# A change to a kernel

A Trainium2 kernel in Tile. Each change is traced through the code before it is run; then its result is given, and at the end why.

## The inputs

From the reference program:

~~~python
D_MODEL = 1024
BATCH = 1
SEQ = 512
DEPTH = 1
GRID_W = 64
CTX_LEN = 256
CHUNK = 64
HG_HEADS = 8
HG_DK = 128
HG_DV = 128
HG_WIDTH = HG_HEADS * HG_DK
MA_INNER = 2 * D_MODEL
MA_HEAD_DIM = 64
MA_HEADS = MA_INNER // MA_HEAD_DIM
MA_GROUPS = 8
MA_STATE = 128
MA_CONV = 5
MA_XB = MA_INNER + MA_GROUPS * MA_STATE
MA_XBC = MA_XB + MA_GROUPS * MA_STATE
PEER_HEADS = 8
PEER_NKEYS = 128
PEER_EXPERTS = PEER_NKEYS * PEER_NKEYS
PEER_TOPK = 16
PEER_DKEY = 256
PEER_BLOCK = 128
DN_ALPHA = (2.0 * DEPTH) ** 0.25
DN_BETA = (8.0 * DEPTH) ** -0.25
LN_EPS = 1e-6
STATE_SIZES = (HG_WIDTH, HG_WIDTH, HG_WIDTH, MA_XB, MA_HEADS, MA_HEADS)
READ_SIZES = (HG_WIDTH, HG_WIDTH, MA_GROUPS * MA_STATE, MA_INNER, D_MODEL, D_MODEL)
STATE_DIM = sum(STATE_SIZES)
IN_DIM = STATE_DIM + sum(READ_SIZES)
kernel_name = 'hybrid_hgrn2_ssd_peer_dit_block'
_first_inputs = setup_inputs
_narrow_inputs = setup_inputs
~~~

The reference program's inputs, by name, type and shape:

~~~text
x: float32 [1, 512, 1024]
c: float32 [1, 1024]
ctx: float32 [1, 256, 1024]
c_ctx: float32 [1024]
w_ada: float32 [1, 1024, 6144]
b_ada: float32 [1, 6144]
w_in: float32 [1, 1024, 13376]
hg_lb_logits: float32 [2, 2, 1024]
hg_norm_w: float32 [1, 128]
ma_conv_w: float32 [1, 4096, 5]
ma_conv_b: float32 [1, 4096]
ma_dt_bias: float32 [1, 2, 32]
ma_a_log: float32 [1, 2, 32]
ma_d: float32 [1, 32]
ma_norm_w: float32 [1, 2048]
w_branch_a: float32 [1, 1024, 1024]
w_branch_b: float32 [1, 2048, 1024]
w_out: float32 [1, 1024, 1024]
ln1_g: float32 [1, 1024]
ln1_b: float32 [1, 1024]
peer_wq: float32 [1, 1024, 2048]
peer_subkeys: float32 [1, 8, 2, 128, 128]
peer_u: float32 [1, 16384, 1024]
peer_v: float32 [1, 16384, 1024]
ln2_g: float32 [1, 1024]
ln2_b: float32 [1, 1024]
~~~

## The kernel

This version passes the check below. Parts that the changes do not touch are left out, as marked.

~~~python
import itertools
import math
from contextlib import ExitStack
import numpy as np
import concourse.bass as bass
import concourse.tile as tile
from concourse import mybir
F32 = mybir.dt.float32
F32R = mybir.dt.float32r
BF = mybir.dt.bfloat16
U8 = mybir.dt.uint8
I32 = mybir.dt.int32
# ... lines 13 to 18 left out
P = 128
D = 1024
KD = 8
T = 512
TT = 4
TC = 256
TA = T + TC
HEADS = 8
# ... lines 27 to 39 stand in the diff
    cols = []
    for h in range(HEADS):
        cols += [O_FF + h * P, O_FB + h * P, O_IV + h * P, O_Q + h * P, O_OG + h * P]
    for g in range(GROUPS):
# ... lines 44 to 47 left out
def constants():
    i = np.arange(P)
    a = i[:, None]
    b = i[None, :]
    f = np.float32
    cst = [np.eye(P), a <= b, a >= b, a > b, a < b, np.ones((P, P)), np.broadcast_to(i.astype(f)[None, :], (P, P))]
    return np.ascontiguousarray(np.concatenate([np.asarray(x).astype(f) for x in cst], 1))
C_ID, C_LE, C_GE, C_GT, C_LT, C_ONE, C_IOTA = range(7)
class K:
# ... lines 57 to 59 left out
    def pool(self, name, bufs=1, space=None):
# ... lines 61 to 65 left out
    def setup(self):
        nc, a = self.nc, self.a
        self.cp = self.pool("consts")
        self.st = nc.gpsimd
        self.wp = self.pool("weights")
        self.dram = self.pool("dram", space=DRAM)
        self.pp_cm = self.tc.tile_pool(name="psum", bufs=1, space=PSUM)
        self.pp = self.pp_cm.__enter__()
        cst = self.cp.tile([P, 7, P], F32, name="cst")
# ... lines 75 to 78 left out
        self.ones_r = self.cp.tile([P, P], F32R, name="ones_r")
        nc.vector.tensor_copy(self.ones_r, self.ones)
        self.eps = self.cp.tile([P, 1], F32, name="eps")
# ... lines 82 to 84 left out
    def split(self, hi, lo, src):
        nc = self.nc
        return (nc.scalar.activation(hi, src, AF.Copy),
                nc.vector.tensor_tensor(lo, src, hi.bitcast(F32), op=ALU.subtract))
    def weights(self, src):
        return self.weights_split(*self.weights_load(src))
    def weights_load(self, src):
        w = self.wp.tile([P, KD, P], F32, name="w_raw", bufs=3)
        return w, self.nc.sync.dma_start(w, src)
# ... lines 94 to 100 stand in the diff
        wh, wl = wts
        for k in ks:
            h, l = (xh[k][:, sl], xl[k][:, sl]) if isinstance(xh, list) else (xh[:, k, sl], xl[:, k, sl])
            nc.tensor.matmul(ps, lhsT=wh[:, k], rhs=h, start=first and k == ks[0], stop=False)
            nc.tensor.matmul(ps, lhsT=wh[:, k], rhs=l, start=False, stop=False)
            nc.tensor.matmul(ps, lhsT=wl[:, k], rhs=h, start=False, stop=last and k == ks[-1])
    def ada_setup(self):
        nc, a, cp = self.nc, self.a, self.cp
        cc = cp.tile([P, 2, KD], F32, name="cc")
        nc.sync.dma_start(cc, a["cc"])
        nc.scalar.activation(cc, cc, AF.Silu)
        self.cl = cp.tile([P, KD, 32], F32, name="cl")
        for i in range(2):
            nc.vector.tensor_copy(self.cl[:, :, 16 * i:16 * i + 16], cc[:, i].unsqueeze(2).to_broadcast([P, KD, 16]))
        self.bada = cp.tile([P, 48], F32, name="bada")
# ... lines 116 to 120 left out
    def ada_cols(self, blk, row):
        nc = self.nc
        tp = self.ps().rearrange("p (a b c d) -> p a b c d", a=4, b=4, c=2)
        for q in range(4):
            nc.tensor.transpose(tp[:, q].rearrange("p a b c -> p (a b c)"), row[:, q * P:(q + 1) * P], self.ident)
        md = self.cp.tile([P, 2, 4, 4], F32, name=f"mod{blk}")
# ... lines 127 to 130 left out
    def ada_rest(self):
        nc, a = self.nc, self.a
        for blk in (1, 2):
# ... lines 134 to 136 left out
                    w = self.wp.tile([P, D], F32, name="w_raw", bufs=3)
# ... lines 138 to 140 left out
            row = self.cp.tile([P, 512], F32, name=f"ada_row{blk}")
# ... lines 142 to 159 left out
    def ps(self, tag="wk", bufs=6):
        return self.pp.tile([P, 512], F32, name=tag, bufs=bufs)
# ... lines 162 to 167 left out
        for sl in (slice(0, T), slice(T, TA))[:2 if with_ctx else 1]:
            pt = self.ps("mm", 2)[:, :sl.stop - sl.start]
            self.mm3(pt, wts, self.uh, self.ul, sl)
            yield pt
    def tmp(self):
        return self.tpool.tile([P, T], F32, name="tmp", bufs=7)
    def silu_ps(self, dst, ps, n=T):
# ... lines 175 to 177 left out
        nc.scalar.activation(h, ps, AF.Copy, scale=0.5)
        nc.scalar.activation(t, ps, AF.Tanh, scale=0.5)
# ... lines 180 to 192 left out
        nc.scalar.activation(r, ps, AF.Ln, bias=self.eps, scale=1.0 / n)
        nc.scalar.activation(r, r, AF.Exp, scale=-0.5)
        return r
    def hgrn(self):
        nc, a = self.nc, self.a
        with self.tc.tile_pool(name="o", bufs=1, side="right", reuse_waits="tile") as op:
# ... lines 199 to 210 left out
                pa = self.ps("mm", 2)
# ... lines 212 to 215 left out
    def hgrn_heads(self):
        nc, a = self.nc, self.a
        with self.tc.tile_pool(name="hg", bufs=1, reuse_waits="tile") as hp:
# ... lines 219 to 231 left out
            nc.scalar.activation(e, e, AF.Exp)
# ... lines 233 to 239 left out
            cur, before = {}, iter(())
            for _ in self.hgrn_inputs(hp, 0, fm, fa, cur):
                pass
            for h in range(HEADS):
                nxt = {}
                scan = self.hgrn_scan(hp, h, mask, hw, cur)
                if h + 1 < HEADS:
                    plan = zip(HPLAN, self.hgrn_inputs(hp, h + 1, fm, fa, nxt))
                else:
                    self.dt_proj()
                    plan = zip(HLAST, self.gate_b)
# ... lines 251 to 256 stand in the diff
    def hgrn_inputs(self, hp, h, fm, fa, res):
        nc = self.nc
        V, A = nc.vector, nc.scalar
        mul = ALU.mult
        F = hp.tile([P, 2, TA], F32, name="hg_F", bufs=2)
        Kk = hp.tile([P, 2, TA], F32, name="hg_K", bufs=2)
        for d in range(2):
            for n, p in enumerate(self.proj(5 * h + d, True)):
                A.activation(F[:, d, :TC] if n else F[:, d, TC:], p, AF.Tanh, scale=0.5)
                if n == 0:
                    yield
            V.tensor_scalar(F[:, d], F[:, d], fm[:, d, h:h + 1], fa[:, d, h:h + 1], op0=mul, op1=ALU.add)
            V.tensor_scalar(Kk[:, d], F[:, d], -1.0, 1.0, op0=mul, op1=ALU.add)
            yield
        vT = hp.tile([P, TA], F32, name="hg_vT")
        for n, p in enumerate(self.proj(5 * h + 2, True)):
            A.activation(vT[:, :TC] if n else vT[:, TC:], p, AF.Copy)
            if n == 0:
                yield
        v = hp.tile([P, 6, P], F32, name="hg_v", bufs=2)
        for i0, n in ((0, 2), (2, 4)):
# ... lines 278 to 280 left out
            A.activation(v[:, i0:i0 + n], tp[:, :n], AF.Copy)
        yield
# ... lines 283 to 289 left out
    def hgrn_scan(self, hp, h, mask, hw, inputs):
        nc = self.nc
        V, A = nc.vector, nc.scalar
        mul = ALU.mult
# ... lines 294 to 301 left out
        ps = self.ps().rearrange("p (a b) -> p a b", b=P)
# ... lines 303 to 308 left out
        cur, off = F, 0
        for lv in range(9):
# ... lines 311 to 356 left out
            cur, off = nxt, off + nb // 2
# ... lines 358 to 366 left out
        sp = self.ps().rearrange("p (a b) -> p a b", b=P)
# ... lines 368 to 379 left out
        yield
        pr = next(sums)
        r = self.rstd_ps(pr, P)
        o = self.tmp()
        V.tensor_tensor(o, po, r, op=mul)
        V.scalar_tensor_tensor(o, o, hw, sog, op0=mul, op1=mul)
        self.split(self.oh[h], self.ol[h], o)
    def dt_proj(self):
# ... lines 388 to 390 left out
        w = self.wp.tile([P, KD, 64], F32, name="w_raw", bufs=3)
        nc.sync.dma_start(w, a["w_dt"])
        wh = self.wp.tile([P, KD, 64], F32R, name="w_hi", bufs=2)
        wl = self.wp.tile([P, KD, 64], F32R, name="w_lo", bufs=2)
        self.split(wh, wl, w)
        pt, pc = self.ps("mm", 2)[:64], self.ps("mm", 2)[:64, :TC]
        self.mm3(pt, (wh, wl), self.uh, self.ul, slice(0, T))
        self.mm3(pc, (wh, wl), self.uh, self.ul, slice(T, TA))
# ... lines 399 to 401 left out
        nc.scalar.activation(x[:, :TC], pc, AF.Identity, bias=self.dt_col[:, 0:1])
    def dt_stage(self):
        nc, a = self.nc, self.a
        V, A = nc.vector, nc.scalar
# ... lines 406 to 411 stand in the diff
        with self.tc.tile_pool(name="dt", bufs=1, reuse_waits="tile") as dp:
            col, x = self.dt_col, self.dt_x
            ea = dp.tile([64, 1], F32, name="dt_a")
            A.activation(ea, col[:, 1:2], AF.Exp)
            def t_(nm, dt=F32):
                return dp.tile([64, TA], dt, name="dt_" + nm)
            e, s, y, dt, dA = t_("e"), t_("s"), t_("y"), t_("dt"), t_("dA")
            A.activation(e, x, AF.Abs)
            A.activation(e, e, AF.Exp, scale=-1.0)
# ... lines 421 to 436 left out
            V.copy_predicated(lnd, small, x)
            dtt = dp.tile([P, 6, 64], F32, name="dt_tok")
            dAt = [dp.tile([P, 6, 64], F32, name=f"dA_tok{d}") for d in range(2)]
            for src in (dt, dA):
# ... lines 441 to 443 left out
                if src is dt:
                    A.activation(dtt, tp, AF.Copy)
                else:
                    for d in range(2):
                        V.memset(dAt[d], 0.0)
                        A.activation(dAt[d].rearrange("p c (g d h) -> p (c g) d h", d=2, h=4)[:, :, d],
                                     tp.rearrange("p c (g d h) -> p (c g) d h", d=2, h=4)[:, :, d], AF.Copy)
# ... lines 451 to 455 left out
            A.activation(l.rearrange("p (c t) -> p c t", t=P), lp, AF.Copy)
            self.split(self.l_hl[0], self.l_hl[1], l)
            bias = s[:, :T]
            V.tensor_tensor(bias, lnd[:, TC:], l, op=ALU.subtract)
            b_hl = [dp.tile([64, T], F32R, name=f"b_hl{i}") for i in range(2)]
            self.split(b_hl[0], b_hl[1], bias)
            for i in range(2):
                self.dma_r(self.b_scr[i], b_hl[i])
            wp_ = self.ps()[:, :384].rearrange("p (c n) -> p c n", n=64)
            for c in range(6):
                for d in range(2):
# ... lines 467 to 472 stand in the diff
            tp = tp.rearrange("p (c g d h) -> p c g d h", c=6, g=8, d=2)
            A.activation(self.est[:, :, 0].rearrange("p c (g h) -> p c g h", h=4), tp[:, :5, :, 0], AF.Exp)
            for st, c in enumerate((1, 0, 5, 4, 3)):
                A.activation(self.est[:, st, 1].rearrange("p (g h) -> p g h", h=4), tp[:, c, :, 1], AF.Exp)
            self.dump("dt", dt)
            self.dump("wgt", self.wgt)
    def ssd(self):
        nc, a = self.nc, self.a
        V = nc.vector
        with self.tc.tile_pool(name="ssd", bufs=1, reuse_waits="tile") as sp:
            cw = sp.tile([P, 32, 6], F32, name="cw")
            nc.sync.dma_start(cw, a["conv"])
            V.tensor_scalar(cw, cw, 0.5, None, op0=ALU.mult)
            nw = sp.tile([P, 2, 16], F32, name="ma_nw")
            nc.sync.dma_start(nw, a["ma_cols"])
            LH = [sp.tile([24, 8, P], F32R, name=f"LH{i}") for i in range(2)]
            RH = [sp.tile([24, T], F32R, name=f"RH{i}") for i in range(2)]
            ES = sp.tile([24, 4, P], F32R, name="ES")
            for q in range(4):
                st = self.tmp()[:24]
                nc.sync.dma_start(st, a["ssd_sel"][:, q * T:(q + 1) * T])
                if q < 2:
                    dst = [LH[i][:, 4 * q:4 * q + 4].rearrange("p a b -> p (a b)") for i in range(2)]
                else:
# ... lines 497 to 506 stand in the diff
                V.memset(pads[i], 0.0)
                V.memset(padc[i], 0.0)
            self.yz = self.dram.tile([16, P, T], F32, name="yz_scr")
            cnt = [0]
            def conv(idx, ch, dst, with_ctx):
# ... lines 512 to 514 left out
                for n, p in enumerate(self.proj(idx, with_ctx)):
                    tok = n == 0
                    if tok:
                        nc.scalar.activation(pd[:, :, 2:10].rearrange("p w r -> p r w"),
                                             p.rearrange("p (r w) -> p r w", r=8), AF.Copy)
                    else:
                        nc.scalar.activation(pcx[:, 2:2 + TC], p, AF.Copy)
# ... lines 522 to 525 left out
                    ac = part(self.tmp())
# ... lines 527 to 529 left out
                    th = part(self.tmp())
                    nc.scalar.activation(th, ac, AF.Tanh)
                    V.scalar_tensor_tensor(part(dst[:, -T:] if tok else dst), th, 1.0, ac, op0=ALU.add, op1=ALU.mult)
                    yield
            gates = itertools.chain(self.gates_a(), self.gate_b)
            cur, before = {}, iter(())
            for _ in self.ssd_inputs(sp, 0, conv, cur):
# ... lines 537 to 543 stand in the diff
                    plan = zip(LAST, gates)
# ... lines 545 to 550 stand in the diff
        self.yz_cm = self.tc.tile_pool(name="yz", bufs=1, side="right", reuse_waits="tile")
        yzp = self.yz_cm.__enter__()
        self.yzt = [[yzp.tile([P, KD, T], F32R, name=f"yz{i}{j}") for j in range(2)] for i in range(2)]
        def load_yz(k):
            w = self.wp.tile([P, 2, T], F32, name="w_raw", bufs=3)
            nc.sync.dma_start(w, self.yz[k:k + 2].rearrange("k p t -> p k t"))
            self.split(*(y[k // 8][:, k % 8:k % 8 + 2] for y in self.yzt), w)
        k = 0
        for _ in gates:
# ... lines 560 to 565 left out
    def gates_a(self):
        nc = self.nc
        for j in range(8):
            y = self.tmp()
            nc.sync.dma_start(y, self.ya[j])
            t = self.tmp()
            nc.scalar.activation(t, next(self.proj(88 + 2 * j, False)), AF.Tanh, scale=0.5)
            nc.vector.scalar_tensor_tensor(t, t, 1.0, y, op0=ALU.add, op1=ALU.mult)
            self.st.dma_start(self.gab[0, j], t)
            yield
    def gates_b(self):
        for j in range(8):
            t = self.tmp()
            self.nc.scalar.activation(t, next(self.proj(89 + 2 * j, False)), AF.Tanh, scale=0.5)
            self.st.dma_start(self.gab[1, j], t)
            yield
    def ssd_inputs(self, sp, g, conv, res):
        nc = self.nc
        V, A = nc.vector, nc.scalar
        mul, add = ALU.mult, ALU.add
        base = 40 + 6 * g
        xs = []
        for j in range(2):
            xs.append(sp.tile([P, TA], F32, name="xs", bufs=4))
            yield from conv(base + j, 2 * g + j, xs[j], True)
        B = sp.tile([P, TA], F32, name="Bc", bufs=2)
        yield from conv(base + 2, 16 + g, B, True)
        C = sp.tile([P, T], F32, name="Cc", bufs=2)
        z = []
        res.update(xs=xs, B=B, C=C, z=z)
        yield from conv(base + 3, 24 + g, C, False)
        for j in range(2):
            pz = next(self.proj(base + 4 + j, False))
            zz = sp.tile([P, T], F32, name="z", bufs=4)
            h, t = self.tmp(), self.tmp()
            pv = pz.rearrange("p (r w) -> p r w", r=8)
            A.activation(h.rearrange("p (w r) -> p r w", r=8), pv, AF.Copy, scale=0.5)
            A.activation(t.rearrange("p (w r) -> p r w", r=8), pv, AF.Tanh, scale=0.5)
# ... lines 604 to 610 stand in the diff
        xs, B, C, z = (inputs[k] for k in ("xs", "B", "C", "z"))
        for i in range(2):
            self.dma_r(RH[8 * i:8 * i + 8], self.l_hl[i][8 * g:8 * g + 8])
            self.dma_r(LH[16 + 4 * i:20 + 4 * i], self.b_scr[i, 8 * g:8 * g + 8].rearrange("p (c s) -> c p s", s=P))
        xt = sp.tile([P, 6, 256], F32, name="x_tok")
        for j in range(2):
            for i0, n in ((0, 2), (2, 4)):
# ... lines 618 to 620 left out
                A.activation(xt[:, i0:i0 + n, j * P:(j + 1) * P], tp[:, :n], AF.Copy)
        bt = sp.tile([P, 6, P], F32, name="B_tok")
        for i0, n in ((0, 2), (2, 4)):
# ... lines 624 to 626 left out
            A.activation(bt[:, i0:i0 + n], tp[:, :n], AF.Copy)
        yield
        xw = [sp.tile([P, 6, 256], F32, name=f"xw{d}") for d in range(2)]
        for d, c0, c1 in ((0, 0, 2), (1, 0, 2), (0, 2, 5), (1, 3, 6)):
            w = self.wgt[:, c0:c1, 8 * g + 4 * d:8 * g + 4 * d + 4].unsqueeze(3).to_broadcast([P, c1 - c0, 4, 64])
            V.tensor_tensor(xw[d][:, c0:c1].rearrange("p c (h n) -> p c h n", n=64),
                            xt[:, c0:c1].rearrange("p c (h n) -> p c h n", n=64), w, op=mul)
        hs = sp.tile([P, 5, 2, 256], F32, name="h_st")
        for st in range(5):
            ps = self.ps().rearrange("p (a b) -> p a b", b=256)
            for d, c in ((0, st), (1, (1, 0, 5, 4, 3)[st])):
                nc.tensor.matmul(ps[:, d], lhsT=bt[:, c], rhs=xw[d][:, c], start=True, stop=True)
            if st == 0:
                A.activation(hs[:, 0], ps, AF.Copy)
            else:
                w = self.est[:, st, :, 4 * g:4 * g + 4].unsqueeze(3).to_broadcast([P, 2, 4, 64])
                V.tensor_tensor(hs[:, st].rearrange("p d (h n) -> p d h n", n=64),
                                hs[:, st - 1].rearrange("p d (h n) -> p d h n", n=64), w, op=mul)
                V.tensor_tensor(hs[:, st], hs[:, st], ps, op=add)
        yield
        cbp = self.ps().rearrange("p (a b) -> p a b", b=P)
# ... lines 648 to 671 stand in the diff
        for j in range(2):
            if j:
                Ms = scores(j)
            yield
            yi = self.ps()
            for c in range(4):
                for hh in range(2):
                    nc.tensor.matmul(yi[64 * hh:64 * hh + 64, c * P:(c + 1) * P],
                                     lhsT=xt[:, 2 + c, (2 * j + hh) * 64:(2 * j + hh) * 64 + 64],
                                     rhs=Ms[hh][:, c * P:(c + 1) * P], start=True, stop=True)
            td = []
# ... lines 683 to 689 stand in the diff
                    nc.tensor.matmul(pi[:, c * P:(c + 1) * P],
                                     lhsT=hs[:, 1 + (3 - c if d else c), d, j * P:(j + 1) * P],
                                     rhs=C[:, c * P:(c + 1) * P], start=True, stop=True)
                V.tensor_tensor(E, E, pi, op=mul)
# ... lines 694 to 700 stand in the diff
            V.tensor_tensor(z[j], y, z[j], op=mul)
            ys.append(z[j])
            yield
        sq = [self.tmp() for _ in ys]
# ... lines 705 to 708 left out
        yield
        r = self.rstd_ps(next(sums), 256)
        for j in range(2):
            i = 2 * g + j
            V.scalar_tensor_tensor(ys[j], ys[j], nw[:, 0, i:i + 1], r, op0=mul, op1=mul)
            self.st.dma_start(self.yz[i], ys[j])
            if "yz" in self.dbg:
                nc.sync.dma_start(self.dbg["yz"][i], ys[j])
    def merge(self):
        nc, a, tc = self.nc, self.a, self.tc
        V, A = nc.vector, nc.scalar
        mul, add, sub = ALU.mult, ALU.add, ALU.subtract
        self.tp_cm.__exit__(None, None, None)
        with ExitStack() as rs:
            gm = rs.enter_context(tc.tile_pool(name="gm", bufs=1, reuse_waits="tile"))
            g_t = gm.tile([P, D], F32, name="g_row")
            self.gate_row(2, g_t)
            self.g2 = self.dram.tile([P, D], F32, name="g2_scr")
# ... lines 727 to 735 left out
                    w = self.wp.tile([P, 4, 256], F32, name="w_raw", bufs=3)
# ... lines 737 to 740 left out
                pb = self.ps("mm", 2)
# ... lines 742 to 758 left out
            po = rs.enter_context(tc.tile_pool(name="post", bufs=1, side="right", reuse_waits="tile"))
            wo.append([po.tile([P, KD, 256], F32R, name=f"wo{i}") for i in range(2)])
            load_wo(3)
            row = {}
            for nm in ("ln1_g", "ln1_b"):
                row[nm] = po.tile([P, D], F32, name=nm)
                nc.sync.dma_start(row[nm], a[nm].to_broadcast([P, D]))
            self.x1 = self.dram.tile([TT, P, D], F32, name="x1_scr")
            xs, zs = [], []
            for i in range(TT):
                xs.append(po.tile([P, D], F32, name="x_in", bufs=4))
                nc.sync.dma_start(xs[i], a["x"][i * P:(i + 1) * P])
                A.activation(xs[i], xs[i], AF.Copy, scale=ALPHA)
            def out_proj(i, qs):
                for q in qs:
                    ps = self.ps("mm", 2)[:, :256]
# ... lines 775 to 778 left out
                    sl = slice(q * 256, (q + 1) * 256)
                    t = po.tile([P, 256], F32, name="g_mix", bufs=2)
                    V.tensor_tensor(t, ps, self.g1[:, sl], op=mul)
                    nc.gpsimd.tensor_tensor(xs[i][:, sl], xs[i][:, sl], t, op=add)
            self.acts = self.dram.tile([P, P, T], F32, name="act_scr")
            def tail(*tiles):
                z = [xs[i] for i in tiles]
                self.norm(po, [(x, x) for x in z], row["ln1_g"], row["ln1_b"])
                xn = [po.tile([P, D], F32, name="xn", bufs=2) for _ in z]
                self.norm(po, list(zip(z, xn)))
                for n, i in enumerate(tiles):
                    self.st.dma_start(self.x1[i], z[n])
                    if "x1" in self.dbg:
                        nc.sync.dma_start(self.dbg["x1"][i], z[n])
                    self.modulated_T(po, xn[n], self.uh, self.ul, self.sc2, self.sh2, slice(i * P, (i + 1) * P))
# ... lines 794 to 797 left out
            for i in (2, 3):
                out_proj(i, (0,))
            out_proj(2, (1, 2, 3))
            tail(0)
# ... lines 802 to 810 stand in the diff
        wts = self.weights(self.a["u"][e])
        ps = self.ps("mm", 2)[:, sl]
        self.mm3(ps, wts, self.uh, self.ul, sl)
        self.nc.scalar.activation(act, ps, AF.Gelu)
        self.st.dma_start(self.acts[e, :, sl], act)
    def route(self, pp, iT):
        nc, a = self.nc, self.a
        V, A = nc.vector, nc.scalar
        mul, add = ALU.mult, ALU.add
        sk = pp.tile([P, 16, P], F32, name="subk")
        nc.sync.dma_start(sk, a["subk"])
        s = [pp.tile([P, 16, P], F32, name=f"s{i}") for i in range(TT)]
        for n in range(16):
            wts = self.weights(a["wq"][n])
            pq = self.ps("mm", 2)
            self.mm3(pq, wts, self.uh, self.ul, slice(0, T))
            q = pp.tile([P, T], F32, name="q", bufs=2)
            A.activation(q, pq, AF.Copy)
            pc = self.ps().rearrange("p (a b) -> p a b", b=P)
            for i in range(TT):
                nc.tensor.matmul(pc[:, i], lhsT=q[:, i * P:(i + 1) * P], rhs=sk[:, n], start=True, stop=True)
            for i in range(TT):
                A.activation(s[i][:, n], pc[:, i], AF.Copy)
# ... lines 834 to 840 stand in the diff
            V.match_replace(src, val[:, :8], src, -3.0e38)
            V.max(val[:, 8:], src)
            V.max_index(idx[:, 8:], val[:, 8:], src)
        yield
        for i in range(TT):
            v = pp.tile([P, 8, 2, 16], F32, name="tk_v", bufs=2)
            ix = pp.tile([P, 8, 2, 16], U32, name="tk_i", bufs=2)
            for n in range(16):
                top16(s[i][:, n], v[:, n // 2, n % 2], ix[:, n // 2, n % 2])
                if n % 3 == 2:
                    yield
            xf = pp.tile([P, 8, 2, 16], F32, name="tk_f", bufs=2)
            V.tensor_copy(xf, ix)
            cand = big()
            V.tensor_tensor(cand.rearrange("p h (a b) -> p h a b", b=16), v[:, :, 0].unsqueeze(3).to_broadcast([P, 8, 16, 16]),
                            v[:, :, 1].unsqueeze(2).to_broadcast([P, 8, 16, 16]), op=add)
            tv = pp.tile([P, 8, 16], F32, name="tk_tv", bufs=2)
            pos = pp.tile([P, 8, 16], U32, name="tk_pos", bufs=2)
            for h in range(8):
                top16(cand[:, h], tv[:, h], pos[:, h])
                if h % 2 == 1:
                    yield
            top, tv = tv, pp.tile([P, 8, 16], F32, name="tk_e", bufs=2)
            V.tensor_tensor(tv, top, top[:, :, 0:1].to_broadcast([P, 8, 16]), op=ALU.subtract)
            A.activation(tv, tv, AF.Exp)
            sm = pp.tile([P, 8], F32, name="tk_sm", bufs=2)
# ... lines 867 to 870 left out
            for j in range(2):
# ... lines 872 to 884 left out
                sel = pp.tile([P, 8, 16], F32, name="tk_sel", bufs=4)
# ... lines 886 to 905 left out
    def gates(self, gp, iT):
        nc = self.nc
        V, A = nc.vector, nc.scalar
# ... lines 909 to 911 left out
        for i in range(TT):
            stage = gp.tile([P, P, P], F32, name="stage")
            for t0 in range(0, P, 8):
# ... lines 915 to 917 left out
                def hot(nm):
                    return gp.tile([P, 4, P, 2], BF, name=nm, bufs=2)
# ... lines 920 to 925 left out
                for b in range(2):
# ... lines 927 to 932 left out
                    A.activation(stage[:, :, t1:t1 + 4].rearrange("p i t -> p t i"), ps, AF.Copy)
                yield
            for q in range(4):
                self.st.dma_start(self.G[i, :, 32 * q:32 * q + 32], stage[:, 32 * q:32 * q + 32])
    def peer(self):
        nc, a, tc = self.nc, self.a, self.tc
        V, A = nc.vector, nc.scalar
        self.G = self.dram.tile([TT, P, P, P], F32, name="G_scr")
        acts = self.acts
        vo = self.pool("v_ops")
        with tc.tile_pool(name="peer", bufs=1, reuse_waits="tile") as cp:
            iT = [cp.tile([P, T], BF, name=f"iT{j}") for j in range(5)]
# ... lines 945 to 951 stand in the diff
                    yield
            us = u_stage()
            with tc.tile_pool(name="route", bufs=1, reuse_waits="tile") as pp:
                rt = self.route(pp, iT)
                next(rt)
                for _ in rt:
                    next(us)
            with tc.tile_pool(name="gates", bufs=1, reuse_waits="tile") as gp:
                for n, _ in enumerate(self.gates(gp, iT)):
                    if n % 2:
                        next(us)
                for _ in us:
                    pass
        self.pp_cm.__exit__(None, None, None)
        mul, add, sub = ALU.mult, ALU.add, ALU.subtract
# ... lines 967 to 989 stand in the diff
                    n = e - P + NT
                    if n < 6:
                        vh, vl = (x.rearrange("p a b -> p (a b)")[:, n * D:(n + 1) * D].rearrange("p (a b) -> p a b", b=P)
                                  for x in (self.uh, self.ul))
                    else:
                        vh, vl = (vp.tile([P, KD, P], F32R, name=f"v_late{i}{n}") for i in range(2))
                    self.split(vh, vl, w)
                else:
                    vh, vl = self.weights(a["v"][e])
                return wh, wl, vh.rearrange("p a b -> p (a b)"), vl.rearrange("p a b -> p (a b)")
            def accum(e, i, wh, wl, vh, vl, js=(0, 1)):
                ts = slice(i * P, (i + 1) * P)
                for n, (w, v) in enumerate(((wh, vh), (wh, vl), (wl, vh))):
# ... lines 1003 to 1005 left out
            for e in range(P - NT):
                with ExitStack() as late:
                    if e < 2:
                        for ins in self.u_ins:
                            late.enter_context(tc.issue_after(ins.ins))
# ... lines 1011 to 1020 stand in the diff
                z = zs[i]
                for j in range(2):
                    for e in range(P - NT, P):
                        accum(e, i, *ops[e - P + NT], (j,))
                    sl = slice(j * 512, (j + 1) * 512)
                    t = vp.tile([P, T], F32, name="g_ffn", bufs=2)
                    V.tensor_tensor(t, acc[i][j], g2[:, sl], op=mul)
                    V.tensor_tensor(z[:, sl], z[:, sl], t, op=add)
                self.norm(vp, [(z, z)], row["ln2_g"], row["ln2_b"], 512)
                for j in range(2):
                    sl = slice(j * 512, (j + 1) * 512)
                    nc.sync.dma_start(self.out[i * P:(i + 1) * P, sl], z[:, sl])
    def norm(self, pool, xs, gain=None, shift=None, chunk=D):
        V = self.nc.vector
        mul, add = ALU.mult, ALU.add
        def col(nm, n=1):
            return [pool.tile([P, n], F32, name=nm, bufs=4) for _ in xs]
        st, mv, r, v, t, nb = col("ln_st", 12), col("ln_mv", 2), col("ln_r"), col("ln_v"), col("ln_t"), col("ln_nb")
        N = range(len(xs))
        parts = [slice(c, c + chunk) for c in range(0, D, chunk)]
# ... lines 1041 to 1087 left out
    def front(self):
        nc, a = self.nc, self.a
        V, A = nc.vector, nc.scalar
# ... lines 1091 to 1094 left out
        self.tp_cm = self.tc.tile_pool(name="tmp", bufs=1, reuse_waits="tile")
# ... lines 1096 to 1099 left out
        with self.tc.tile_pool(name="front", bufs=1, reuse_waits="tile") as fp:
            wv = a["w_ada"][:, :2 * D].rearrange("(k p) (j h c) -> h k p j c", p=P, j=2, h=2)
            xs, ws = [], [[], []]
            def load_x(src):
                xs.append(fp.tile([P, D], F32, name="x_in", bufs=6))
                nc.sync.dma_start(xs[-1], src)
            def load_ada(h):
                for k in range(KD):
                    ws[h].append(fp.tile([P, 2, 512], F32, name="ada_w", bufs=12))
# ... lines 1109 to 1132 left out
            def modulation(h):
                row = fp.tile([P, 256], F32, name="ada_row", bufs=2)
# ... lines 1135 to 1144 left out
            def modulate(h, n):
                sl = (slice(0, T), slice(T, TA))[n]
# ... lines 1147 to 1159 left out
            out = [(self.ps("mm", 2), self.ps()[:, :TC]) for _ in range(2)]
# ... lines 1161 to 1178 left out
def emit(tc, a, out, dbg=None, stop=None, skip=()):
    with ExitStack() as ctx:
        k = K(ctx, tc, a, out, dbg)
        for st in ST:
            if st not in skip:
                getattr(k, st)()
            if st == stop:
                return
def hg_masks():
    s = np.arange(P)[:, None]
    t = np.arange(P)[None, :]
    m = [((s >> (l + 1)) == (t >> (l + 1))) & ((s >> l) != (t >> l)) for l in range(7)]
    return np.ascontiguousarray(np.concatenate(m, 1).astype(np.int32))
def ssd_consts():
    sel = np.zeros((24, 2048), np.float32)
    lh = sel[:, :1024].reshape(24, 8, P)
    rh = sel[:, 1024:1536].reshape(24, 4, P)
    es = sel[:, 1536:].reshape(24, 4, P)
    for hl in range(2):
        for d in range(2):
            for h in range(4):
                row = hl * 8 + d * 4 + h
                lh[row, d * 4 + h] = 1.0
                es[row, d * 2 + h // 2, (h % 2) * 64:(h % 2) * 64 + 64] = 1.0
        for c in range(4):
# ... lines 1204 to 1211 stand in the diff
    return np.ascontiguousarray(np.stack([v[:, :, o:o + n] for o in cols]))
def c_(x):
    return np.ascontiguousarray(x)
def layout(x, c, ctx, c_ctx, w_ada, b_ada, w_in, hg_lb_logits, hg_norm_w,
           ma_conv_w, ma_conv_b, ma_dt_bias, ma_a_log, ma_d, ma_norm_w,
           w_branch_a, w_branch_b, w_out, ln1_g, ln1_b,
           peer_wq, peer_subkeys, peer_u, peer_v, ln2_g, ln2_b):
# ... lines 1219 to 1221 left out
    d["cc"] = c_(np.stack([c[0].reshape(KD, P).T, c_ctx.reshape(KD, P).T], 1))
# ... lines 1223 to 1227 left out
    d["hg_w"] = c_(hg_norm_w.reshape(P, 1))
    d["hg_mask"] = hg_masks()
    rows = np.arange(64).reshape(2, GROUPS, 4).transpose(1, 0, 2).reshape(64)
    d["w_dt"] = c_(blocks(w_in[0], [O_DT], 64)[0][:, :, rows])
# ... lines 1232 to 1238 stand in the diff
    d["w_out"] = c_(blocks(w_out[0], range(0, D, 256), 256).reshape(4, P, 2, 4, 256).transpose(0, 2, 1, 3, 4))
    d["ln1_g"], d["ln1_b"] = c_(ln1_g), c_(ln1_b)
    d["ln2_g"], d["ln2_b"] = c_(ln2_g), c_(ln2_b)
    d["wq"] = blocks(peer_wq[0], range(0, 2 * D, P))
# ... lines 1243 to 1247 left out
def kernel(**inputs):
    import concourse.bacc as bacc
    from concourse.bass_utils import run_bass_kernel_spmd
    arrays = layout(**{k: np.asarray(v) for k, v in inputs.items()})
# ... lines 1252 to 1254 left out
    out = nc.dram_tensor("out", (T, D), F32, kind="ExternalOutput").ap()
# ... lines 1256 to 1258 left out
    return r.results[0]["out"].reshape(1, T, D)
~~~

## The check

Each version is built for the chip and then run in the instruction-level simulator with its race detector on. The run must end, and the outputs must be finite and agree with the reference within bounds. A version can fail by a data race, a semaphore race, a deadlock, NaN or inf, wrong values, a read of memory that it has not written, or a refusal by the build. The simulator fills memory that was never written with NaN and refuses most reads of bytes that still belong to an earlier tile. Tile gives a tile its slot at its first write; tiles of one tag take their slots in the order in which the code first writes them, while other ready work may be reordered; a deadlock over slots is found when the kernel is built.

## Change 1, to the kernel above

~~~diff
--- before.py
+++ after.py
@@ -27,13 +27,16 @@
 GROUPS = 8
 EPS = 1e-6
 ALPHA = 2.0 ** 0.25
-EARLY = 9
+EARLY = 10
+LE = 1
 NB = 1
+HP = 65
+NE = 3
+NM = 3
 HPLAN = ("b", "s", "s", "ss", "s", "ss", "s", "ss")
 HLAST = ("bss", "sss", "sss", "ss")
-PLAN = ("b", "bs", "s", "", "bs", "", "s", "", "s")
+PLAN = ("", "b", "bss", "", "s", "b", "", "s", "s")
 LAST = ("bs", "bs", "bs", "s", "s", "s")
-NEG = -1e30
 O_FF, O_FB, O_IV, O_XH, O_B, O_DT = 0, 1024, 2048, 3072, 5120, 6144
 O_Q, O_OG, O_C, O_Z, O_GA, O_GB = 6208, 7232, 8256, 9280, 11328, 12352
 def w_in_blocks():
@@ -94,7 +97,8 @@
     def weights_split(self, w, ld):
         wh = self.wp.tile([P, KD, P], F32R, name="w_hi", bufs=2)
         wl = self.wp.tile([P, KD, P], F32R, name="w_lo", bufs=2)
-        self.w_ins = (ld,) + self.split(wh, wl, w)
+        with self.tc.high_priority(offset=HP):
+            self.w_ins = (ld,) + self.split(wh, wl, w)
         return wh, wl
     def mm3(self, ps, wts, xh, xl, sl, first=True, last=True, ks=range(KD)):
         nc = self.nc
@@ -251,6 +255,8 @@
                 for steps, _ in plan:
                     for c in steps:
                         next(before if c == "b" else scan, None)
+                for _ in before:
+                    pass
                 cur, before = nxt, scan
             for _ in before:
                 pass
@@ -406,6 +412,7 @@
         mul, add = ALU.mult, ALU.add
         sc = self.tpool.tile
         self.wgt = sc([P, 6, 64], F32, name="wgt")
+        self.dts = self.dram.tile([P, P], F32, name="dts_scr")
         self.est = sc([P, 5, 2, 32], F32, name="est")
         self.b_scr = self.dram.tile([2, 64, T], F32R, name="b_scr")
         self.l_hl = [sc([64, T], F32R, name=f"l_hl{i}") for i in range(2)]
@@ -467,6 +474,10 @@
                     nc.tensor.matmul(wp_[:, c], lhsT=self.cst[:, (C_GT, C_LT)[d]], rhs=dAt[d][:, c], start=d == 0, stop=d == 1)
             A.activation(self.wgt, wp_, AF.Exp)
             V.tensor_tensor(self.wgt, self.wgt, dtt, op=mul)
+            both = dtt[:, 2:].rearrange("p c (g d h) -> p (c g) d h", d=2, h=4)
+            dts = dp.tile([P, 32, 4], F32, name="dt_both")
+            V.tensor_tensor(dts, both[:, :, 0], both[:, :, 1], op=add)
+            self.st.dma_start(self.dts, dts.rearrange("p a b -> p (a b)"))
             tp = self.ps()[:, :384]
             for d in range(2):
                 nc.tensor.matmul(tp, lhsT=self.ones, rhs=dAt[d].rearrange("p c n -> p (c n)"), start=d == 0, stop=d == 1)
@@ -497,10 +508,12 @@
                     dst = RH if q == 2 else [ES.rearrange("p a b -> p (a b)")]
                 for d in dst:
                     V.tensor_copy(d, st)
-            ng = self.tmp()[:, :3 * P]
-            nc.sync.dma_start(ng, a["neg"])
-            neg = sp.tile([P, 3, P], BF, name="neg")
-            V.tensor_copy(neg.rearrange("p a b -> p (a b)"), ng)
+            ng = self.tmp()[:, :2 * P]
+            nc.sync.dma_start(ng, a["tri"])
+            tri = sp.tile([P, 2, P], U8, name="tri")
+            V.tensor_copy(tri.rearrange("p a b -> p (a b)"), ng)
+            dts = sp.tile([P, 4, 32], F32, name="dts")
+            nc.sync.dma_start(dts.rearrange("p a b -> p (a b)"), self.dts)
             pads = [sp.tile([P, 64, 12], F32, name=f"pad{i}") for i in range(2)]
             padc = [sp.tile([P, TC + 4], F32, name=f"padc{i}") for i in range(2)]
             for i in range(2):
@@ -537,7 +550,7 @@
                 pass
             for g in range(GROUPS):
                 nxt = {}
-                scan = self.ssd_group(sp, g, cur, LH[g % 2], RH[g % 2], ES, neg, nw)
+                scan = self.ssd_group(sp, g, cur, LH[g % 2], RH[g % 2], ES, tri, dts, nw)
                 if g + 1 < GROUPS:
                     plan = zip(PLAN, self.ssd_inputs(sp, g + 1, conv, nxt))
                 else:
@@ -545,6 +558,8 @@
                 for steps, _ in plan:
                     for c in steps:
                         next(before if c == "b" else scan, None)
+                for _ in before:
+                    pass
                 cur, before = nxt, scan
             for _ in before:
                 pass
@@ -604,7 +619,7 @@
             V.scalar_tensor_tensor(zz, t, 1.0, h, op0=add, op1=mul)
             z.append(zz)
             yield
-    def ssd_group(self, sp, g, inputs, LH, RH, ES, neg, nw):
+    def ssd_group(self, sp, g, inputs, LH, RH, ES, tri, dts, nw):
         nc = self.nc
         V, A = nc.vector, nc.scalar
         mul, add = ALU.mult, ALU.add
@@ -648,24 +663,21 @@
         for c in range(4):
             nc.tensor.matmul(cbp[:, c], lhsT=B[:, TC + c * P:TC + (c + 1) * P], rhs=C[:, c * P:(c + 1) * P],
                              start=True, stop=True)
-        cb = sp.tile([P, T], F32, name="CB")
-        A.activation(cb.rearrange("p (a b) -> p a b", b=P), cbp, AF.Copy)
+        cb = sp.tile([P, 4, P], F32, name="CB")
+        A.activation(cb, cbp, AF.Copy)
         def scores(j):
             Ms = []
             for hh in range(2):
-                L = []
+                ps = [self.ps().rearrange("p (a b) -> p a b", b=P) for _ in range(2)]
                 for d in range(2):
-                    ps = self.ps()
-                    nc.tensor.matmul(ps, lhsT=LH[:, 4 * d + 2 * j + hh], rhs=RH, start=True, stop=False)
-                    nc.tensor.matmul(ps.rearrange("p (a b) -> p a b", b=P), lhsT=neg[:, 2],
-                                     rhs=neg[:, d:d + 1].to_broadcast([P, 4, P]), start=False, stop=True)
-                    le = sp.tile([P, T], F32, name="Lm", bufs=4)
-                    A.activation(le, ps, AF.Exp)
-                    L.append(le)
-                M = sp.tile([P, T], F32, name="Mm", bufs=2)
-                V.tensor_tensor(M, L[0], L[1], op=add)
+                    nc.tensor.matmul(ps[d], lhsT=LH[:, 4 * d + 2 * j + hh], rhs=RH.rearrange("p (a b) -> p a b", b=P), start=True, stop=True)
+                V.copy_predicated(ps[0], tri[:, :1].to_broadcast([P, 4, P]), ps[1])
+                M = sp.tile([P, 4, P], F32, name="Mm", bufs=NM)
+                A.activation(M, ps[0], AF.Exp)
+                n = 4 * g + 2 * j + hh
+                V.copy_predicated(M, tri[:, 1:].to_broadcast([P, 4, P]), dts[:, :, n:n + 1].to_broadcast([P, 4, P]))
                 V.tensor_tensor(M, M, cb, op=mul)
-                Ms.append(M)
+                Ms.append(M.rearrange("p a b -> p (a b)"))
             return Ms
         Ms = scores(0)
         ys = []
@@ -683,7 +695,7 @@
             for d in range(2):
                 pe = self.ps()
                 nc.tensor.matmul(pe, lhsT=ES[:, 2 * d + j], rhs=RH, start=True, stop=True)
-                E = self.tmp()
+                E = sp.tile([P, T], F32, name="E", bufs=NE)
                 A.activation(E, pe, AF.Exp)
                 pi = self.ps()
                 for c in range(4):
@@ -694,7 +706,7 @@
                 td.append(E)
             V.tensor_tensor(td[0], td[0], td[1], op=add)
             V.tensor_tensor(td[0], td[0], yi, op=add)
-            y = self.tmp()
+            y = td[0]
             V.scalar_tensor_tensor(y, xs[j][:, TC:], nw[:, 1, 2 * g + j:2 * g + j + 1], td[0], op0=mul, op1=add)
             if g == 0 and j == 0:
                 self.dump("y0", y)
@@ -802,9 +814,10 @@
             out_proj(3, (1, 2, 3))
             tail(1)
             for e in range(EARLY):
+                if e == EARLY - LE:
+                    with tc.issue_after(self.n_ins[1].ins):
+                        tail(2, 3)
                 self.u_tile(e, slice(0, 256), gt()[:, :256])
-            with tc.issue_after(self.n_ins[1].ins):
-                tail(2, 3)
             self.dump("u2h", self.uh.bitcast(F32))
             self.dump("u2l", self.ul.bitcast(F32))
     def u_tile(self, e, sl, act):
@@ -834,7 +847,7 @@
         iota = pp.tile([P, 16, 16], BF, name="iota16")
         V.tensor_copy(iota, self.cst[:, C_IOTA, :16].unsqueeze(2).to_broadcast([P, 16, 16]))
         def big():
-            return pp.tile([P, 8, 256], F32, name="big", bufs=2)
+            return pp.tile([P, 8, 256], F32, name="big")
         def top16(src, val, idx):
             V.max(val[:, :8], src)
             V.max_index(idx[:, :8], val[:, :8], src)
@@ -945,7 +958,7 @@
             def u_stage():
                 for e in range(P):
                     sl = slice(256 if e < EARLY else 0, T)
-                    act = cp.tile([P, T], F32, name="act", bufs=6)[:, sl]
+                    act = cp.tile([P, T], F32, name="act", bufs=4)[:, sl]
                     self.u_tile(e, sl, act)
                     if e == P - 5:
                         self.u_ins = self.w_ins
@@ -967,23 +980,25 @@
         NT = 8
         with tc.tile_pool(name="vst", bufs=1, reuse_waits="tile") as vp, \
                 tc.tile_pool(name="v_ps", bufs=1, space=PSUM, reuse_waits="tile") as pp:
+            zs = [vp.tile([P, D], F32, name=f"x1_{i}") for i in range(TT)]
             g2 = vp.tile([P, D], F32, name="g2")
-            nc.sync.dma_start(g2, self.g2)
-            row = {}
-            for nm in ("ln2_g", "ln2_b"):
-                row[nm] = vp.tile([P, D], F32, name=nm)
-                nc.sync.dma_start(row[nm], a[nm].to_broadcast([P, D]))
+            row = {nm: vp.tile([P, D], F32, name=nm) for nm in ("ln2_g", "ln2_b")}
             acc = [[pp.tile([P, T], F32, name=f"acc{i}{j}") for j in range(2)] for i in range(TT)]
+            def gated(e):
+                at = vo.tile([P, 2, T], F32, name="at", bufs=2)
+                nc.sync.dma_start(at, acts[e:e + 2].rearrange("e p t -> p e t"))
+                g = vo.tile([P, TT, 2, P], F32, name="g", bufs=2)
+                nc.sync.dma_start(g, self.G[:, :, e:e + 2].rearrange("i p e t -> p i e t"))
+                av = at.rearrange("p e (i t) -> p e i t", t=P)
+                V.tensor_tensor(av, av, g.rearrange("p i e t -> p e i t"), op=mul)
+                return at
             def operands(e):
                 late = e >= P - NT
-                at = vo.tile([P, T], F32, name="at", bufs=2)
-                nc.sync.dma_start(at, acts[e])
-                g = vo.tile([P, TT, P], F32, name="g", bufs=2)
-                nc.sync.dma_start(g, self.G[:, :, e].rearrange("i p t -> p i t"))
-                V.tensor_tensor(at, at, g.rearrange("p i t -> p (i t)"), op=mul)
-                wh = (vp if late else vo).tile([P, T], F32R, name="Wh_l" if late else "Wh", bufs=NT if late else 2)
-                wl = (vp if late else vo).tile([P, T], F32R, name="Wl_l" if late else "Wl", bufs=NT if late else 2)
-                self.split(wh, wl, at)
+                if e % 2 == 0:
+                    self.gated = gated(e)
+                wh, wl = ((vp if late else vo).tile([P, T], F32R, name=nm + "_l" * late, bufs=NT if late else 2)
+                          for nm in ("Wh", "Wl"))
+                self.split(wh, wl, self.gated[:, e % 2])
                 if late:
                     w = self.wp.tile([P, KD, P], F32, name="w_raw", bufs=3)
                     nc.sync.dma_start(w, a["v"][e])
@@ -1011,10 +1026,11 @@
                     op = operands(e)
                 for i in range(TT):
                     accum(e, i, *op)
+            nc.sync.dma_start(g2, self.g2)
+            for nm in row:
+                nc.sync.dma_start(row[nm], a[nm].to_broadcast([P, D]))
             ops = [operands(e) for e in range(P - NT, P)]
-            zs = []
             for i in range(TT):
-                zs.append(vp.tile([P, D], F32, name=f"x1_{i}"))
                 nc.sync.dma_start(zs[i], self.x1[i])
                 A.activation(zs[i], zs[i], AF.Copy, scale=ALPHA)
             for i in range(TT):
@@ -1204,8 +1220,8 @@
             rh[16 + hl * 4 + c, c] = 1.0
     s = np.arange(P)[:, None]
     t = np.arange(P)[None, :]
-    neg = [np.where(s <= t, 0.0, NEG), np.where(s >= t, 0.0, NEG), np.eye(P)]
-    return sel, np.ascontiguousarray(np.concatenate(neg, 1).astype(np.float32))
+    tri = [s > t, s == t]
+    return sel, np.ascontiguousarray(np.concatenate(tri, 1).astype(np.float32))
 def blocks(w, cols, n=P):
     k = w.shape[0] // P
     v = w.reshape(k, P, w.shape[1]).transpose(1, 0, 2)
@@ -1232,7 +1248,7 @@
     d["dt_col"] = c_(np.stack([ma_dt_bias[0].reshape(64)[rows], ma_a_log[0].reshape(64)[rows]], 1))
     d["conv"] = c_(np.concatenate([ma_conv_w[0].reshape(32, P, 5), ma_conv_b[0].reshape(32, P, 1)], 2).transpose(1, 0, 2))
     d["ma_cols"] = c_(np.stack([ma_norm_w[0].reshape(16, P).T, np.repeat(ma_d[0], 64).reshape(16, P).T], 1))
-    d["ssd_sel"], d["neg"] = ssd_consts()
+    d["ssd_sel"], d["tri"] = ssd_consts()
     cols = [j * P for j in range(8)]
     d["w_a"] = blocks(w_branch_a[0], cols)
     d["w_b"] = c_(blocks(w_branch_b[0], cols).reshape(8, P, 2, KD, P).transpose(0, 2, 1, 3, 4).reshape(16, P, KD, P))
~~~

### Trace

1. Inventory, in diff order.
   - Constants: `EARLY` 9→10; new `LE`, `HP`, `NE`, `NM`; new `PLAN`; `NEG` gone.
   - `weights_split`: the split runs under `high_priority` (tags `w_hi`, `w_lo`, two slots each).
   - `hgrn_heads` and `ssd`: each drains `before` per trip.
   - `dt_stage`: DRAM `dts_scr`, SBUF `dt_both`.
   - `ssd`: `neg` becomes `tri` (U8) plus `dts`.
   - `scores`: two PSUM tiles, two `copy_predicated`, one Exp; `Mm` has 3 slots, `Lm` is gone.
   - `E` moves to its own tag with 3 slots; `y` aliases `td[0]`.
   - `merge`: `tail(2, 3)` moves before the last early tile.
   - `big` 2→1, `act` 6→4.
   - `peer`: `at` and `g` hold two experts; loads of `g2`, `row` move later; `zs` is declared earlier.
   - Host: `tri` replaces `neg`.

2. Score algebra. Partition is s, column is t. The old mask kept direction 0 for s<=t and direction 1 for s>=t, and summed both exponentials. The new code copies `ps[1]` into `ps[0]` where `s > t`, so one Exp covers both off-diagonal halves. On the diagonal the old sum had two terms. The bias is `lnd - l` and the row term adds `l`, so each term is exp(lnd) = dt, and the sum is dt0 + dt1. The second `copy_predicated` places `dts` there. Could Exp overflow on the unwanted triangle? The copy into `ps[0]` precedes the Exp, so the growing half of direction 0 is replaced first, and only the unwanted half of `ps[1]` remains, which is never copied.

3. Index of `dts`. `dtt[:, 2:]` has c = 2..5, the four token chunks, matching `xt[:, 2 + c]`. Columns are (g d h), with strides 8, 4, 1. `(c g)` merges because 8 groups times 8 equals the c stride of 64. The sum is laid out as c*32 + g*4 + h. The reader views `[P, 4, 32]` and takes n = 4g + 2j + hh: for g=0 j=0 hh=0, n=0; for g=3 j=1 hh=0, n=14; for g=7 j=1 hh=1, n=31. Head h = 2j+hh agrees with `LH[:, 4 * d + 2 * j + hh]`. The values come from `dtt`, written by `A.activation(dtt, tp, AF.Copy)` before the add.

4. Who writes `dts_scr` before its read? `self.st.dma_start(self.dts, ...)` is on the gpsimd queue and the read is on sync. The two queues give no completion order. `self.dts` is a tile of `self.dram`, so Tile derives the RAW wait, just as for `b_scr`. The whole [P, P] block is written: 32*4 = 128 columns.

5. Legality of the PSUM copy. The Trainium skill's PSUM page allows VectorE one tensor input from PSUM. `V.copy_predicated(ps[0], tri..., ps[1])` has the mask in SBUF and the data in PSUM, with an fp32 output in PSUM. One PSUM input, a 4-byte write: legal. The later copy has mask and data in SBUF, both starting at partition 0, so the differing-quadrant hazard does not arise. The mask is U8, filled by `tensor_copy` with exact 0 and 1. The broadcasts give [P, 4, P] on all three operands. Matmul `ps[d]` opens and closes its own group with `start=True, stop=True` on its own bank; PE then V then ACT on `ps[0]` are ordered by dependencies on the tile.

6. PSUM slots. `wk` has 6. `scores` holds two at once where it previously wrote one at a time; `ps[0]` is first written, then `ps[1]`, and both are released after the Exp and the copy. There is no yield inside. `yi` follows, then `pe` and `pi`. Peak is `yi` + `pe` + `pi` + a few others, within six.

7. `PLAN`, run by hand. `ssd_inputs` yields 2+2+2+1+2 = 9, and `PLAN` has 9 entries. `ssd_group` yields 7 times: after `bt`, after `hs`, then two per j, then one after `sq`. The new plan has s at entries 3,3,5,8,9, so five, leaving the scan after `scores(1)`; b at 2,3,6 gives the remaining three advances: y of j=1, `sq`, final. The added drain then finds nothing, or finishes anything left.

8. Could the shift produce a slot cycle? `xs` has 4 slots: entry 1 writes xs(g+1)[0] over xs(g-1)[0], whose last read (j=0) was in the previous trip. Entry 3 writes xs(g+1)[1]; the last read of xs(g-1)[1] is the b at entry 2, earlier in code. `x_tok` and `h_st` (one slot) are rewritten by the s of entry 3, after that b. B at entry 5, C at 7, z at 8 and 9 follow the b at 6, which sends z(g-1) out. `Mm`: scores(1) needs a fourth M, and the first was read by `yi` of j=0 already. `E`: j=1 takes slot three and one released after y of j=0. All readers precede the writer in code. For g=7, `LAST` has three b and six s, and the drain follows.

9. `tmp` (7 slots): `E` and `y` left it. What `self.total(sq[0])` keeps for `next(sums)` is held from entry 3 to 6, the same distance as before, while conv takes two at a time. Lighter than before. `y = td[0]` writes in place over the same elements it reads, elementwise, which is safe.

10. hgrn drain: `HPLAN` is unchanged; extra advances only finish the earlier head, in code order. Its left-out yields cannot be counted, but the old scan had to be completed for a correct result.

11. `merge`: at e=9, EARLY-LE=9, so `tail(2, 3)` runs before `u_tile(9)`. `tail` writes columns 256..511 of `uh`, `ul`; `u_tile` reads 0..255, written by the tails 0 and 1. `self.n_ins[1]` is evaluated before `tail(2, 3)` replaces it. `u_stage` starts at 256 for e<10, so every act column is written once.

12. `peer` pairs. `operands(0)` loads acts[0:2] and G e 0:2; `operands(1)` reuses `self.gated`. Middle e=61 uses e=60's pair; 120 is even, so late e=120..127 also begins on a load. `g` as "p e i t" has steps 128, 256, 1 and `av` matches in shape; three free dims, as in `cand`. `at` is freed after the odd split, with two slots. The `e < 2` edges on `u_ins` only add order from earlier instructions. `g2`, `row` and `zs` are loaded before the last loop reads them.

13. Space. `at` and `g` add 8 KiB to `v_ops`, which stays open throughout. Against it, `act` gives back 4 KiB and `big` 8 KiB in routing, so routing shrinks. The gates phase grows by 4 KiB net and the last phase by 8 KiB. Known in the last phase: about 80 for `vst`, 48 for `uh`/`ul`, 28 weights, 24 `v_ops`, near 10 constants, about 190 of 208 KiB. In the gates phase the number of `hot` tiles is left out, so the total cannot be formed. In ssd, `Lm` returns 8 KiB against 6 for `E` and 2 for `Mm`.

14. `high_priority(offset=HP)` only moves ready splits earlier; first writes within `w_hi` and `w_lo` keep code order, and dependencies remain.

15. Weighing: no fault was followed to a failure. The residual risks are the unseen gates space and the priority shift. The riskiest new access is the PSUM-to-PSUM `copy_predicated`, closed by its SBUF mask leaving a single PSUM input. The forecast is that the check will be met.

Verdict before the run: it passes the check (chance of passing: 77 in 100).

### Result

The version passed the check.

## Why change 1 passed

A near version deadlocked:

~~~text
DeadlockException: Deadlock detected!
Tile x_tok_5922 (needed by I-5926, InstActivation from kernel.py::624) is waiting for a slot of tag 'x_tok' (without tag= or offset=, a tile's tag is its name) of pool 'ssd' (bufs=1); all of that tag's slots are held by x_tok_5421.
Tile xs_5954 (needed by I-5995, InstTensorScalarPtr from kernel.py::533) is waiting for a slot of tag 'xs' (without tag= or offset=, a tile's tag is its name) of pool 'ssd' (bufs=4); all of that tag's slots are held by xs_5070, xs_5340, xs_5453, xs_5804.
[cut]
~~~

From that version to this one (the hunks that bear on the fault; 9 others are left out):

~~~diff
--- before.py
+++ after.py
@@ -28,9 +28,13 @@
 EPS = 1e-6
 ALPHA = 2.0 ** 0.25
-EARLY = 9
+EARLY = 10
+LE = 1
 NB = 1
+HP = 65
+NE = 3
+NM = 3
 HPLAN = ("b", "s", "s", "ss", "s", "ss", "s", "ss")
 HLAST = ("bss", "sss", "sss", "ss")
-PLAN = ("b", "bs", "s", "", "bs", "", "s", "", "s")
+PLAN = ("", "b", "bss", "", "s", "b", "", "s", "s")
 LAST = ("bs", "bs", "bs", "s", "s", "s")
 O_FF, O_FB, O_IV, O_XH, O_B, O_DT = 0, 1024, 2048, 3072, 5120, 6144
@@ -681,10 +692,9 @@
                                      lhsT=xt[:, 2 + c, (2 * j + hh) * 64:(2 * j + hh) * 64 + 64],
                                      rhs=Ms[hh][:, c * P:(c + 1) * P], start=True, stop=True)
-            yield
             td = []
             for d in range(2):
                 pe = self.ps()
                 nc.tensor.matmul(pe, lhsT=ES[:, 2 * d + j], rhs=RH, start=True, stop=True)
-                E = self.tmp()
+                E = sp.tile([P, T], F32, name="E", bufs=NE)
                 A.activation(E, pe, AF.Exp)
                 pi = self.ps()
@@ -695,9 +705,7 @@
                 V.tensor_tensor(E, E, pi, op=mul)
                 td.append(E)
-                if not d:
-                    yield
             V.tensor_tensor(td[0], td[0], td[1], op=add)
             V.tensor_tensor(td[0], td[0], yi, op=add)
-            y = self.tmp()
+            y = td[0]
             V.scalar_tensor_tensor(y, xs[j][:, TC:], nw[:, 1, 2 * g + j:2 * g + j + 1], td[0], op0=mul, op1=add)
             if g == 0 and j == 0:
~~~

The easiest place to break was the interleaving of scans in `ssd`. `x_tok` has one slot, and `yi` of j=1 in the old scan must be written before the new scan's first step refills it.

Here `ssd_group` yields 7 times. The five `s` steps stop the scan just after `scores(1)`. In `PLAN = ("", "b", "bss", "", "s", "b", "", "s", "s")`, the `b` of entry 2 is advance 6. It issues `yi`, both `E` and `y` for j=1, the last reads of `xt`, `hs` and `xs[1]`. Only then do entry 3's new `xs[1]` and its `ss` come.

The near version had two more yields per j (after `yi`, and `if not d`), 11 in all, under `PLAN` starting `("b", "bs", ...)`. The `s` of entry 2 came after advance 7, which stopped before `yi` of j=1. So `x_tok_5922` waits on `x_tok_5421`. The read of `xs[1]` came at advance 10, past the three `b` of that `PLAN` (advances 6, 7 and 8), so `xs_5954` likely waits on `xs_5070`. The rest of the cycle is cut; likely it runs through the shared `wk` slots.

The rule comes from the message and the stated slot order: a tag's slot must be freed by readers that can still be issued. The build gave no program, so nothing reaches a chip.

The trace in hindsight. The forecast was right. Steps 7 and 8 decided it. The recount agrees: 2+4+1 = 7 yields, 9 input yields, `s` at 3,3,5,8,9, `b` at 2,3,6, so j=1 finishes at entry 2, ahead of the new `x_tok` and `xs[1]`.

One clause is false, without harm: step 8 lists B at entry 5 among the writes that follow the `b` at 6, but entry 5 comes before it. B has two slots, and the last read of B(g-1), by `cbp` at advance 3, was in the previous trip, so step 8's conclusion stands.

Step 10 rested on left-out yields and step 13's gates phase on left-out tiles. Step 6's "a few others" and step 14 rested on a guess about slots and the builder. The pass settles the doubts over gates space and the priority shift for this build and check. It does not settle the chip's behaviour for the PSUM `copy_predicated` (not run on a chip).

To carry over. When a change moves yields or plan letters between interleaved generators, count advances by hand. Check that, for each tag with few slots, the old scan's last reader is issued before the new scan's first write.
